# A change to a kernel

A Trainium2 kernel in raw Bass. Each change is traced through the code before it is run; then its result is given, and at the end why.

## The inputs

From the reference program:

~~~python
D_MODEL = 1024
BATCH = 1
SEQ = 512
DEPTH = 1
RET_HEADS = 4
RET_DK = 128
RET_DV = 256
RET_CHUNK = 128
DIFF_HEADS = 4
DIFF_DK = 128
DIFF_DV = 256
Q_BLOCK = 128
ROPE_THETA = 10000.0
N_GROUPS = 4
EXPERTS_PER_GROUP = 8
N_EXPERTS = 32
TOP_K = 2
D_EXPERT = 512
MOE_BLOCK = 128
EPS = 1e-6
RET_QK = 512
RET_V = 1024
DIFF_QK = 1024
DIFF_V = 1024
IN_OFFSETS = (512, 1024, 2048, 3072, 4096, 5120, 6144, 7168)
D_IN = 8192
CHUNK = 64
D_MIX = D_MODEL
ATTN_HEADS = 8
ATTN_KV_HEADS = 2
HEAD_DIM = 64
ATTN_GROUP = ATTN_HEADS // ATTN_KV_HEADS
WINDOW = 128
WIN_CHUNKS = WINDOW // CHUNK
BAND = (WIN_CHUNKS + 1) * CHUNK
D_ATTN = ATTN_HEADS * HEAD_DIM
D_KV = ATTN_KV_HEADS * HEAD_DIM
POOL_WINDOWS = (2, 4, 8, 16)
POOL_GROUPS = len(POOL_WINDOWS)
D_POOL = D_MIX - D_ATTN
POOL_GROUP_DIM = D_POOL // POOL_GROUPS
D_IN_2 = D_ATTN + 2 * D_KV + D_POOL
REL_BUCKETS = 32
REL_MAX_DIST = 128
PEER_KEYS = 128
PEER_EXPERTS = PEER_KEYS * PEER_KEYS
PEER_HEADS = 8
PEER_TOPK = 16
def setup_inputs(seed=0):
    out = dict(first_inputs(seed))
    for name, value in second_inputs(seed + 1).items():
        if name != "x":
            out[name + "_2"] = value
    return out
def setup_inputs(seed=0):
    import zlib
    import numpy as np
    out = dict(_drawn_inputs(seed))
    spreads = {}
    factors = {'lam_q1': 3.571,
     'lam_k1': 4.196,
     'lam_q2': 3.612,
     'lam_k2': 2.946,
     'diff_norm': 4.716,
     'b_router_group': 16.313,
     'b_router_expert': 4.253,
     'norm_final': 2.711,
     'norm1_g_2': 4.753,
     'q_norm_g_2': 8.0,
     'k_norm_g_2': 8.0,
     'attn_sinks_2': 8.0,
     'pool_scale_2': 14.675,
     'norm2_g_2': 64.0,
     'rel_bias_2': 4.399}
    for name, (base, spread) in spreads.items():
        noise = np.random.default_rng([zlib.crc32(name.encode()), seed]).standard_normal(out[name].shape)
        drawn = base * np.exp(spread * noise) if base else spread * noise
        out[name] = __import__('jax').numpy.asarray(drawn.astype(out[name].dtype))
    for name, factor in factors.items():
        out[name] = (out[name] * factor).astype(out[name].dtype)
    return out
~~~

## The kernel

This version passes the check below. Parts that the changes do not touch are left out, as marked.

~~~python
from contextlib import ExitStack
import concourse.bass as bass
from concourse import mybir
F32 = mybir.dt.float32
F32R = mybir.dt.float32r
I32 = mybir.dt.int32
U32 = mybir.dt.uint32
ACT = mybir.ActivationFunctionType
ALU = mybir.AluOpType
AX = mybir.AxisListType
P = 128
T = 512
TT = T // P
D = 1024
DC = D // P
# ... lines 16 to 20 left out
SLAB = 4096
# ... lines 22 to 34 left out
DENSE = T - P
GATE_TOKENS = 32
# ... lines 37 to 40 left out
S_MOE = 22
# ... lines 42 to 51 left out
        self.sem, self.n = sem, 0
# ... lines 53 to 76 left out
        for half in range(2):
# ... lines 78 to 85 left out
        src = m.weights[s] if isinstance(s, int) else m.weights[bass.ds(s, 1)].rearrange("a p n -> (a p) n")
# ... lines 87 to 116 left out
    def _(sp):
        load_halves(m, sp, first + 2, min(last + 3, S_MOE))
    @block.gpsimd
    def _(pool):
        for s in range(first + 1, min(last + 2, S_MOE)):
            pool_low(m, pool, s, 0)
def three_passes(pe, out, w, x, start, stop):
    pe.matmul(out, w[0], x[0], start=start, stop=False)
    pe.matmul(out, w[0], x[1], start=False, stop=False)
    return pe.matmul(out, w[1], x[0], start=False, stop=stop)
# ... lines 127 to 148 left out
def split_acts(m, act, dve, source, high, low, counts, ahead=0):
# ... lines 150 to 159 left out
        block = own.enter_context(nc.Block(no_gpsimd_drain=True))
        first, last = jobs[0][0], jobs[-1][0]
        @block.sync
        def _(sp):
            for s in range(first + 2, min(last + 3, S_WQ)):
                load_halves(m, sp, s, s + 1)
        @block.gpsimd
        def _(pool):
            for s in range(first + 1, min(last + 2, S_WQ)):
                pool_low(m, pool, s, s % 2)
        @block.tensor
        def _(pe):
            if source is not None:
                pe.wait_ge(acts_low, DC)
            for s, acts, _, _, _ in jobs:
                pe_features(m, pe, s, acts)
        @block.scalar
        def _(act):
            if source is not None:
                for k in range(DC):
                    act.activation(jobs[0][1][0][:, k, :], source[:, k, :], ACT.Copy).then_inc(acts_high, 1)
            for s in range(first, min(last + 1, S_WQ - 1)):
                for j in range(4):
                    act_high(m, act, s + 1, j, (s + 1) % 2)
# ... lines 184 to 203 left out
        sb = lambda name, shape, dt=F32: own.enter_context(nc.sbuf_tensor(name, shape, dt))
# ... lines 205 to 233 left out
        block = own.enter_context(nc.Block(no_gpsimd_drain=True))
        d = m.dram
        loads = [(c_row[:, :], d.c.to_broadcast([P, D])), (b_ada[:, :], d.b_ada),
                 (pos[:, :], d.positions.to_broadcast([P, T])), (m.const[:, :], d.const),
                 (m.vec[:, :, :], d.vec), (m.dn[:, :], d.diff_norm), (m.small[:, :], d.small),
                 (m.sinks[:, :], d.sinks.to_broadcast([P, SWA_HEADS])), (rel[:, :], d.rel_bias),
                 (buckets[:, :], d.buckets)]
        loads += [(lam_in[:, i, :], a.to_broadcast([P, P])) for i, a in enumerate(d.lams)]
        @block.sync
        def _(sp):
            for s in range(4):
                if s >= 3:
                    sp.wait_ge(m.ada_used, s - 2)
                sp.dma_start(ada[:, s % 3, :], d.w_ada[s]).then_inc(ada_loaded[s % 3], 16)
            sp.dma_start(m.xT[:, :, :], d.x).then_inc(xin, 16)
            sp.wait_ge(xin, 16)
# ... lines 250 to 271 left out
        def _(pe):
            pe.wait_ge(wide_ready, 1)
            pe.wait_ge(small, 16 * len(loads))
            for h in range(SWA_HEADS):
                if h >= 4:
                    pe.wait_ge(dist_sb, h - 3)
                pe.matmul(m.bank[h % 4][:, 0:VEC], rel_wide[:, h, :], buckets[:, :],
                          start=True, stop=True).then_inc(dist_mm, 1)
# ... lines 280 to 318 left out
    chain = lambda instruction: m.chain(dve, instruction)
# ... lines 320 to 322 left out
def stage_norm(nc, m, name, src, dst, scale, work=None):
    work = dst if work is None else work
    squares, total, root, scaled = m.norm_sems
# ... lines 326 to 328 left out
        rstd = own.enter_context(nc.sbuf_tensor(name + "_rstd", [P, T], F32))
        block = own.enter_context(nc.Block(no_gpsimd_drain=True))
        @block.scalar
        def _(act):
            for k in range(DC):
                act.activation(work[:, k, :], src[:, k, :], ACT.Square).then_inc(squares, 1)
            act.wait_ge(total, n + 1)
            act.activation(rstd[:, :], m.bank[4][:, :], ACT.Sqrt, bias=m.eps[:, :], scale=1.0 / D).then_inc(root, 1)
        @block.tensor
        def _(pe):
            for k in range(DC):
                pe.wait_ge(squares, n * DC + k + 1)
                mm = pe.matmul(m.bank[4][:, :], m.ones, work[:, k, :], start=(k == 0), stop=(k == DC - 1))
            mm.then_inc(total, 1)
        @block.vector
        def _(dve):
            dve.wait_ge(root, n + 1)
            m.chain(dve, dve.reciprocal(rstd[:, :], rstd[:, :]))
            for k in range(DC):
                dve.scalar_tensor_tensor(out=dst[:, k, :], in0=src[:, k, :], scalar=scale[:, k:k + 1],
                                         in1=rstd[:, :], op0=ALU.mult, op1=ALU.mult).then_inc(scaled, 1)
def stage_norm_split(nc, m, name, src, dst, scale, shift=None, first=None):
    squares, total, root, scaled = m.norm_sems
    n = m.norms
    m.norms += 1
    high, low = dst
    with ExitStack() as own:
        rstd = own.enter_context(nc.sbuf_tensor(name + "_rstd", [P, T], F32))
        work = own.enter_context(nc.sbuf_tensor(name + "_work", [P, DC, T], F32))
        rounded = m.sem(name + "_rounded")
        block = own.enter_context(nc.Block(no_gpsimd_drain=True))
        @block.sync
        def _(sp):
            if first is not None:
                load_halves(m, sp, first, first + 2)
        @block.gpsimd
        def _(pool):
            if first is not None:
                pool_low(m, pool, first, 0)
# ... lines 368 to 384 left out
        def _(pe):
            for k in range(DC):
                pe.wait_ge(squares, n * DC + k + 1)
                mm = pe.matmul(m.bank[4][:, :], m.ones, work[:, k, :], start=(k == 0), stop=(k == DC - 1))
            mm.then_inc(total, 1)
# ... lines 390 to 408 left out
        block = own.enter_context(nc.Block(no_gpsimd_drain=True))
        half = P // 2
        split_ahead(m, nc, block, rotated[0][0], values[-1][0])
        @block.tensor
        def _(pe):
            for s, _, _ in rotated:
                pe_features(m, pe, s, acts)
            for s, _ in values:
                pe_tokens(m, pe, s, acts)
        @block.vector
        def _(dve):
            chain = lambda instruction: m.chain(dve, instruction)
            for s, dst, chunk in rotated:
                for j in range(4):
                    m.wait_product(dve, s, j)
                    acc = m.bank[j]
                    dve.tensor_tensor(straight[:, :], acc[:, :], m.rot_cos[:, :], ALU.mult)
                    dve.tensor_tensor(crossed[0:half, :], acc[half:P, :], m.rot_sin[half:P, :], ALU.mult)
                    chain(dve.tensor_tensor(crossed[half:P, :], acc[0:half, :], m.rot_sin[0:half, :], ALU.mult))
                    chain(dve.tensor_tensor(dst[:, chunk + j, :], straight[:, :], crossed[:, :], ALU.add))
                    dve.sem_inc(m.emptied, 1)
        @block.scalar
        def _(act):
            for s, _, _ in rotated:
                for j in range(4):
                    act_high(m, act, s + 1, j, 0)
            m.wait_emptied(act, 4 * len(rotated))
            for s, column in values:
                for j in range(4):
                    act_high(m, act, s + 1, j, 0)
                m.wait_product(act, s, 3)
                for j in range(TT):
                    act.activation(vals[:, j, column:column + 512], m.bank[j][:, :], ACT.Copy).then_inc(m.emptied, 1)
# ... lines 442 to 454 left out
        sb = lambda name, shape: own.enter_context(nc.sbuf_tensor(name, shape, F32))
# ... lines 456 to 462 left out
        block = own.enter_context(nc.Block(no_gpsimd_drain=True))
# ... lines 464 to 467 left out
        def _(sp):
            sp.dma_start(decay[:, :, :], m.dram.decay).then_inc(s.decay, 16)
            sp.wait_ge(s.decay, 16)
# ... lines 471 to 497 left out
        def _(act):
            for h in range(HEADS):
                head_norm_act(m, act, o_banks[h % 2], ss_bank, squares, std, h, s)
# ... lines 501 to 522 left out
    gates = {"times_silu": ACT.Silu, "sigmoid": ACT.Sigmoid}
# ... lines 524 to 528 left out
        block = own.enter_context(nc.Block(no_gpsimd_drain=True))
        tiles = [(job, j) for job in jobs for j in range(4)]
        h0 = m.act_splits
        first, last = jobs[0][0], jobs[-1][0]
# ... lines 533 to 553 left out
        def _(pool):
            for s in range(first + 1, min(last + 2, S_MOE)):
                pool_low(m, pool, s, 0)
        @block.tensor
        def _(pe):
            for s, acts, needed, _, _, _ in jobs:
                if needed:
                    pe.wait_ge(low_count, h0 + needed)
                pe_features(m, pe, s, acts)
# ... lines 563 to 638 left out
        sb = lambda name, shape: own.enter_context(nc.sbuf_tensor(name, shape, F32))
# ... lines 640 to 648 left out
        block = own.enter_context(nc.Block(no_gpsimd_drain=True))
# ... lines 650 to 775 left out
def stage_route(nc, m, xT, hT, scale, shift):
    E = EXPERTS
    squares, total, root, scaled = m.norm_sems
    norm = m.norms
    m.norms += 1
    with ExitStack() as own:
        sb = lambda name, shape, dt=F32: own.enter_context(nc.sbuf_tensor("rt_" + name, shape, dt))
        rstd = sb("rstd", [P, T])
# ... lines 784 to 809 left out
        pair_f, second_f = sb("pair_f", [P, BLOCKS]), sb("second_f", [P, BLOCKS])
# ... lines 811 to 819 stand in the diff
        iota = m.const[:, C_IOTA:C_IOTA + P]
        flat = lambda tile: tile[:, :, :].rearrange("p k t -> p (k t)")
        @block.sync
        def _(sp):
            sp.dma_start(w_r[:, :, :], d.w_router).then_inc(loads, 16)
            sp.dma_start(b_r[:, :], d.b_router.to_broadcast([P, 36])).then_inc(loads, 16)
            load_first_expert(m, sp)
# ... lines 827 to 834 stand in the diff
                if t >= 1:
                    pe.wait_ge(rows_ready, 2 * t)
# ... lines 837 to 871 left out
        def _(act):
            for k in range(DC):
                act.activation(hT[:, k, :], xT[:, k, :], ACT.Square).then_inc(squares, 1)
            act.wait_ge(total, norm + 1)
            act.activation(rstd[:, :], m.bank[4][:, :], ACT.Sqrt, bias=m.eps[:, :], scale=1.0 / D).then_inc(root, 1)
# ... lines 877 to 882 stand in the diff
                for i in range(2):
                    act.wait_ge(turned, 2 * t + i + 1)
                    act.activation(rows[:, t % 2, i * 512:(i + 1) * 512], m.bank[5 + i][:, :], ACT.Copy).then_inc(rows_ready, 1)
            act.wait_ge(gx_ready, 1)
            act.activation(gexp[:, :, :], gexp[:, :, :], ACT.Exp).then_inc(gx_done, 1)
            act.activation(m.pair_w[:, 1, :], m.pair_w[:, 1, :], ACT.Exp).then_inc(gx_done, 1)
        @block.vector
        def _(dve):
# ... lines 891 to 938 left out
            src = over[:, :]
            a = 0
            step = 1
            while step < E:
                dve.tensor_copy(scan[:, a, 0:step], src[:, 0:step])
                chain(dve.tensor_tensor(scan[:, a, step:E], src[:, step:E], src[:, 0:E - step], ALU.add))
                src = scan[:, a, :]
# ... lines 946 to 969 left out
            dve.sem_inc(placed, 1)
# ... lines 971 to 974 left out
            dve.wait_ge(table, 1)
# ... lines 976 to 981 stand in the diff
            chain(dve.tensor_scalar(m.pair_w[:, 0, :], m.pair_w[:, 1, :], 1.0, None, ALU.add))
# ... lines 983 to 985 left out
def stage_experts(nc, m):
    F = 512
    E = EXPERTS
    COUNT = 3 * E
# ... lines 990 to 996 stand in the diff
        hid = sb("hid", [P, F])
# ... lines 998 to 1005 stand in the diff
        block = own.enter_context(nc.Block(no_gpsimd_drain=True))
# ... lines 1007 to 1023 left out
        def slabs_before(p):
            return 4 * (S_MOE + p)
        @block.sync
        def _(sp):
            for p in range(2, COUNT):
                for h in range(2):
                    if p >= 3:
                        sp.wait_ge(m.lows, slabs_before(p - 3) + 2 * h + 2)
                    sp.dma_start(raw(p, h), m.weights[slab_at[p]][:, h * half:(h + 1) * half]).then_inc(m.moe_loaded[p % 3][h], 16)
            e = sp.value_load(m.steer[0:1, 0:1], min_val=0, max_val=EXPERTS - 1)
            for i in range(2):
                sp.wait_ge(m.lows, slabs_before(COUNT + i - 3) + 4)
                sp.dma_start(m.over_w[i], m.weights[bass.ds(e * 3 + (S_MOE + i), 1)].rearrange("a p n -> (a p) n")
                             ).then_inc(m.over_gu[0], 16)
        @block.gpsimd
        def _(pool):
            def gather(i, where, sem):
                pool.indirect_dma_start(
                    out=where, out_offset=None, in_=d.h_rows,
                    in_offset=bass.IndirectOffsetOnAxis(ap=m.tokens[:, i:i + 1], axis=0),
                    bounds_check=T - 1, oob_is_err=False).then_inc(sem, 16)
            def store(i):
                pool.wait_ge(y_sb, 2 * i + 2)
# ... lines 1047 to 1056 stand in the diff
            for i in range(2):
                gather(E + i, m.over_x[:, i, :], m.over_x_in[i])
# ... lines 1059 to 1064 left out
        def _(pe):
# ... lines 1066 to 1079 left out
            def into_hidden(i, p, bank, h):
                pe.wait_ge(m.lows, slabs_before(p) + 2 * h + 2)
                for k in range(4 * h, 4 * h + 4):
                    at, cols = slice(k * P, (k + 1) * P), slice(k * F, (k + 1) * F)
# ... lines 1084 to 1098 left out
            def down(i):
# ... lines 1100 to 1103 left out
                for k in range(4):
                    if k % 2 == 0:
                        pe.wait_ge(m.lows, slabs_before(p) + k + 2)
                    for n in range(2):
                        at, cols = slice(k * P, (k + 1) * P), slice(k * D + n * F, k * D + (n + 1) * F)
# ... lines 1109 to 1126 left out
        def _(act):
            def highs(p):
                if p >= 2:
                    act.wait_ge(m.products, slabs_before(p - 1))
                for h in range(2):
                    wait_raw(act, p, h)
                    act.activation(m.high[:, p % 2, h * half:(h + 1) * half], raw(p, h), ACT.Copy).then_inc(m.highs, 2)
            def turned(i):
# ... lines 1135 to 1144 left out
            def hidden(i):
                act.wait_ge(hidt_mm, i + 1)
                if i >= 1:
                    act.wait_ge(m.products, slabs_before(at_down(i - 1) + 1))
                act.activation(hid_high[:, :], m.bank[6][:, :], ACT.Copy).then_inc(hidt_high, 1)
            def out(i):
                if i >= 2:
                    act.wait_ge(y_out[i % 2], 16 * (i // 2))
                act.wait_ge(m.products, slabs_before(at_down(i) + 1))
# ... lines 1154 to 1160 stand in the diff
            for i in range(E):
                if i + 1 < E:
                    highs(at_gate(i + 1))
# ... lines 1164 to 1174 left out
        def _(dve):
            def low(p, h):
                part = slice(h * half, (h + 1) * half)
                dve.wait_ge(m.highs, slabs_before(p) + 2 * h + 2)
                dve.tensor_tensor(m.low[:, p % 2, part], raw(p, h), m.high[:, p % 2, part].bitcast(F32),
                                  ALU.subtract).then_inc(m.lows, 2)
            def turned(i):
# ... lines 1182 to 1186 left out
            def hidden(i):
                dve.wait_ge(gated, i + 1)
                dve.wait_ge(m.products, slabs_before(at_up(i) + 1))
                if i >= 1:
                    dve.wait_ge(hidt_mm, i)
                dve.tensor_tensor(hid[:, :], gate[:, :], m.bank[1][:, :], ALU.mult).then_inc(hid_ready, 1)
# ... lines 1193 to 1205 stand in the diff
            for i in range(E):
                if i + 1 < E:
                    low(at_gate(i + 1), 0)
                    low(at_gate(i + 1), 1)
                hidden(i)
                low(at_down(i), 0)
# ... lines 1212 to 1218 left out
def stage_combine(nc, m, xT):
    with ExitStack() as own:
        rows = own.enter_context(nc.sbuf_tensor("cmb_rows", [P, 2, 2, D], F32))
        arrived = [m.sem(f"cmb_in{i}") for i in range(2)]
        mixed, turned, added = (m.sem(f"cmb_{v}") for v in ("mixed", "turned", "added"))
        block = own.enter_context(nc.Block(no_gpsimd_drain=True))
        @block.sync
        def _(sp):
            for t in range(TT):
                if t >= 2:
                    sp.wait_ge(turned, 2 * (t - 1))
                for k in range(2):
                    first = k * T + t * P
                    sp.dma_start(rows[:, t % 2, k, :], m.dram.y_rows[first:first + P, :]).then_inc(arrived[t % 2], 16)
# ... lines 1233 to 1252 left out
        def _(pe):
            for t in range(TT):
                pe.wait_ge(mixed, t + 1)
                if t >= 2:
                    pe.wait_ge(added, DC * (t - 1))
                for k in range(DC):
                    mm = pe.transpose(m.bank[2 * (t % 2) + k // 4][:, (k % 4) * P:(k % 4 + 1) * P],
                                      rows[:, t % 2, 0, k * P:(k + 1) * P], m.ident)
                    if k % 4 == 3:
                        mm.then_inc(turned, 1)
# ... lines 1263 to 1265 left out
        sb = lambda name, shape: own.enter_context(nc.sbuf_tensor("in2_" + name, shape, F32))
# ... lines 1267 to 1271 left out
        block = own.enter_context(nc.Block(no_gpsimd_drain=True))
        heads = [(S_IN2, j) for j in range(4)] + [(S_IN2 + 2, 0)]
        @block.sync
        def _(sp):
            load_halves(m, sp, S_IN2 + 2, S_IN2 + 5)
        @block.gpsimd
        def _(pool):
            for s in range(S_IN2 + 1, S_IN2 + 4):
                pool_low(m, pool, s, s % 2)
# ... lines 1281 to 1357 left out
def stage_window(nc, m, qT, kT, vals, d_pool, cat):
    with ExitStack() as own:
        sb = lambda name, shape: own.enter_context(nc.sbuf_tensor("swa_" + name, shape, F32))
# ... lines 1361 to 1368 left out
        loads, scores, shifted, exped, probs, turned, turned_sb, out_ready, out_sb, sinks_e, pooled, scored = (
            m.sem(f"swa_{v}") for v in ("loads", "scores", "shifted", "exped", "probs", "turned", "turned_sb", "out",
                                        "out_sb", "sinks", "pooled", "scored"))
        block = own.enter_context(nc.Block(no_gpsimd_drain=True))
        d = m.dram
        @block.sync
        def _(sp):
            for h in range(H):
                sp.dma_start(bias[:, h, :], d.bias_band[h]).then_inc(loads, 16)
            sp.dma_start(pool_w[:, :, :], d.pool_w).then_inc(loads, 16)
            sp.wait_ge(loads, 16 * (H + 1))
# ... lines 1380 to 1425 left out
        def _(act):
# ... lines 1427 to 1434 left out
            for u, (t, half) in enumerate(units):
                if u + 1 < len(units):
                    exponents(u + 1)
                first = first_key(t) // P
# ... lines 1439 to 1487 left out
def stage_peer(nc, m, h, xT):
    H, K, N = PH, TOPK, PK
    RING, ROWS_AHEAD = 4, 5
# ... lines 1491 to 1497 stand in the diff
    ADD_AT = 4
    QUADS = GATE_TOKENS // 4
    high_in, low_in = h
    d = m.dram
    iota = m.const[:, C_IOTA:C_IOTA + P]
    squares, total, root, scaled = m.norm_sems
# ... lines 1504 to 1511 left out
    with ExitStack() as own:
        sb = lambda name, shape, dt=F32: own.enter_context(nc.sbuf_tensor("pe_" + name, shape, dt))
        raw = sb("raw", [P, RING, D])
        high = sb("high", [P, RING, D], F32R)
        low = sb("low", [P, RING, D], F32R)
        with ExitStack() as part:
            pb = lambda name, shape, dt=F32: part.enter_context(nc.sbuf_tensor("pe_" + name, shape, dt))
            work, rstd = pb("work", [P, DC, T]), pb("rstd", [P, T])
        with ExitStack() as part:
            pb = lambda name, shape, dt=F32: part.enter_context(nc.sbuf_tensor("pe_" + name, shape, dt))
            sc = pb("sc", [P, TT, 2 * H, N])
        with ExitStack() as part:
            pb = lambda name, shape, dt=F32: part.enter_context(nc.sbuf_tensor("pe_" + name, shape, dt))
            gt = pb("gt", [P, 2, DENSE // GATE_TOKENS, 8, GATE_TOKENS])
            coef = pb("coef", [P, 4, DENSE])
        table = sb("table", [P, 2, N, GATE_TOKENS])
# ... lines 1528 to 1537 left out
        rows = sb("rows", [P, ROWS_AHEAD, D])
        with ExitStack() as part:
            pb = lambda name, shape, dt=F32: part.enter_context(nc.sbuf_tensor("pe_" + name, shape, dt))
# ... lines 1541 to 1550 left out
        row_gate, row_act, row_coef = sb("row_gate", [P, N]), sb("row_act", [P, N]), sb("row_coef", [P, N])
        e_turned = sb("e_turned", [P, 3, DENSE])
        gl = sb("gl", [P, 2, 4, DENSE])
# ... lines 1554 to 1557 left out
        (highs, lows_pool, lows_dve, done, bank_free, rounded, h_lows, keys_in, q_ready, scored, score_sb, ranked, placed,
         exp_ready, exp_done, turned, turned_sb, row_mm, row_sb, hot_ready, gated, gates_mm, gates_sb, dots, acted,
         weighed, adds, summed, coef_ready, coef_highs, coef_lows, out_ready, stored) = (
            m.sem(f"pe_{x}") for x in (
                "highs", "lows_pool", "lows_dve", "done", "bank_free", "rounded", "h_lows", "keys_in", "q_ready", "scored",
                "score_sb", "ranked", "placed", "exp_ready", "exp_done", "turned", "turned_sb", "row_mm", "row_sb",
                "hot_ready", "gated", "gates_mm", "gates_sb", "dots", "acted", "weighed", "adds", "summed", "coef_ready",
                "coef_highs", "coef_lows", "out_ready", "stored"))
        done_out = m.sem("pe_done_out")
# ... lines 1567 to 1572 stand in the diff
            else:
                engine.wait_ge(lows_dve, g + 1 - BY_POOL)
        @block.sync
        def _(sp):
            for g in range(CHUNKS):
                if g >= RING:
                    wait_low(sp, g - RING)
# ... lines 1580 to 1586 stand in the diff
            for k in range(DC):
                sp.wait_ge(done_out, k + 1)
                sp.dma_start(d.out[:, k, :], xT[:, k, :]).then_inc(stored, 16)
            sp.wait_ge(stored, 16 * DC)
        @block.gpsimd
        def _(pool):
# ... lines 1593 to 1597 left out
            for r in range(2 * N):
# ... lines 1599 to 1605 left out
                pool.indirect_dma_start(
                    out=rows[:, r % ROWS_AHEAD, :], out_offset=None, in_=d.u_rows if r < N else d.v_rows,
                    in_offset=bass.IndirectOffsetOnAxis(ap=place[:, k:k + 1], axis=0)).then_inc(row_in[r % ROWS_AHEAD], 16)
        @block.tensor
        def _(pe):
            def features(g, first, width):
                slot = g % RING
                wait_low(pe, g)
                if g >= 3:
                    pe.wait_ge(bank_free, g - 2)
                for k in range(DC):
                    at = slice(k * P, (k + 1) * P)
                    mm = three_passes(pe, m.bank[g % 3][:, 0:width], [high[:, slot, at], low[:, slot, at]],
                                      [high_in[:, k, first:T], low_in[:, k, first:T]], k == 0, k == DC - 1)
                mm.then_inc(done, 1)
# ... lines 1621 to 1635 left out
            def gates(b):
# ... lines 1637 to 1644 left out
                    mm.then_inc(gates_mm, 1)
            for k in range(DC):
# ... lines 1647 to 1655 stand in the diff
                        pe.matmul(out, high_in[:, k, 0:P].bitcast(F32), m.ident, start=True, stop=False)
                        mm = pe.matmul(out, low_in[:, k, 0:P].bitcast(F32), m.ident, start=False, stop=True)
# ... lines 1658 to 1662 left out
            for u in range(N):
                features(U0 + u, P, DENSE)
# ... lines 1665 to 1676 stand in the diff
                slot = g % RING
# ... lines 1678 to 1685 stand in the diff
                        mm.then_inc(out_ready, 1)
                if v < N - 1:
                    mm.then_inc(done, 1)
# ... lines 1689 to 1693 left out
        def _(act):
# ... lines 1695 to 1709 left out
            def table_out_of(b):
                for quad in (2 * b, 2 * b + 1):
                    block_of, at = quad // QUADS, quad % QUADS
                    if at == 0 and block_of >= 2:
                        act.wait_ge(table_out[block_of % 2], 16 * (block_of // 2))
                    act.wait_ge(gates_mm, quad + 1)
                    act.activation(table[:, block_of % 2, :, 4 * at:4 * at + 4].rearrange("p e c -> p c e"),
                                   m.bank[3 + quad % 4][:, :].rearrange("p (c e) -> p c e", e=N), ACT.Copy).then_inc(gates_sb, 1)
# ... lines 1718 to 1733 stand in the diff
                    act.wait_ge(done, V0 + 4 * (n - 1))
                act.activation(coef_high[n % 2], coef[:, :, :], ACT.Copy).then_inc(coef_highs, 1)
            for k in range(DC):
                act.activation(work[:, k, :], xT[:, k, :], ACT.Square).then_inc(squares, 1)
# ... lines 1738 to 1757 left out
            for u in range(N):
                g, n, j = U0 + u, u // 4, u % 4
                act.wait_ge(done, g + 1)
                if j == 0 and n >= 2:
# ... lines 1762 to 1778 stand in the diff
                while mult < BATCHES and batch_at(mult) + 1 <= u:
                    gate_batch(mult)
                    mult += 1
# ... lines 1782 to 1795 stand in the diff
                    coef_round(n + 1)
                if n + 3 < N // 4:
                    bring(n + 3)
                for j in range(4):
                    if V0 + 4 * n + j + RING < CHUNKS:
                        split(V0 + 4 * n + j + RING)
        @block.vector
        def _(dve):
# ... lines 1804 to 1879 left out
            def hots(b):
# ... lines 1881 to 1886 left out
                for i in range(2):
                    last = dve.tensor_tensor(hot[:, b % 2, i, :, :], bcast(iota, 1, HOT),
# ... lines 1889 to 1895 left out
            def add_row(k):
# ... lines 1897 to 1901 left out
                else:
                    dve.wait_ge(adds, k - 1)
                    dve.scalar_tensor_tensor(out=sums[:, k % 2, :], in0=rows[:, slot, :], scalar=row_coef[:, k:k + 1],
                                             in1=sums[:, k % 2, :], op0=ALU.mult, op1=ALU.add).then_inc(adds, 1)
            def product(n):
# ... lines 1907 to 1913 stand in the diff
            def coef_rest(n):
                dve.wait_ge(coef_highs, n + 1)
                dve.tensor_tensor(coef_low[n % 2], coef[:, :, :], coef_high[n % 2].bitcast(F32), ALU.subtract
# ... lines 1917 to 1928 stand in the diff
            dve.wait_ge(row_sb, 1)
# ... lines 1930 to 1949 stand in the diff
                    take(V0 + v + 3)
# ... lines 1951 to 1961 left out
def stage_overflow(nc, m):
    F = 512
    with ExitStack() as own:
        sb = lambda name, shape, dt=F32: own.enter_context(nc.sbuf_tensor("ov_" + name, shape, dt))
        xT = sb("xT", [P, D])
# ... lines 1967 to 1972 left out
        x, x_in, gu_in = m.over_x, m.over_x_in, m.over_gu
        down_in = [m.sem(f"ov_down{i}") for i in range(2)]
        xt_mm, xt_sb, gu, gated, hid_ready, hidt_mm, hidt_sb, y_mm, y_sb, y_out = (
            m.sem(f"ov_{v}") for v in ("xt_mm", "xt_sb", "gu", "gated", "hid", "hidt_mm", "hidt_sb", "y_mm", "y_sb", "y_out"))
        block = own.enter_context(nc.Block(no_gpsimd_drain=True))
# ... lines 1978 to 2079 left out
def program(nc, d):
    with ExitStack() as ctx:
# ... lines 2082 to 2085 left out
        m.sem = lambda name: nc.alloc_semaphore(name=name)
        keep = lambda name, shape, dt=F32: ctx.enter_context(nc.sbuf_tensor(name, shape, dt))
        m.psum = ctx.enter_context(nc.psum_tensor("psum", [P, 8, 512], F32))
        m.bank = [m.psum[:, i, :] for i in range(8)]
        m.tile_final, m.finals = held("tile_final"), 0
        m.acts_high, m.acts_low, m.act_splits = held("acts_high"), held("acts_low"), 0
        m.half_loaded = [held(f"half_loaded{i}") for i in range(4)]
        m.highs, m.lows = held("slab_highs"), held("slab_lows")
        m.products = held("products")
        m.chain = Chain(held("vector_order"))
        m.emptied, m.emptied_after = held("banks_emptied"), 0
        m.gate_ready, m.gate_used, m.gates = held("gate_ready"), held("gate_used"), 0
# ... lines 2098 to 2103 left out
        m.before = m.const[:, C_BEFORE:C_BEFORE + P]
        m.vec = keep("vec", [P, 5, DC])
# ... lines 2106 to 2114 left out
        m.tokens = keep("tokens", [P, BLOCKS], I32)
# ... lines 2116 to 2118 left out
        m.xT = keep("xT", [P, DC, T])
        xT = m.xT
        before_stages = nc.snapshot_sems()
        with ExitStack() as first:
# ... lines 2123 to 2152 left out
            with ExitStack() as parts:
                do = [parts.enter_context(nc.sbuf_tensor(name, [P, DC, T], F32R)) for name in ("do_high", "do_low")]
                other = parts.enter_context(nc.sbuf_tensor("diff_gate", [P, DC, T], F32))
                stage_linear(nc, m, "mix_out", [
# ... lines 2157 to 2159 left out
                    (S_OUT, h, 2 * DC, "add_scaled", (xT, 0, m.mod[:, 16:24]), None),
                    (S_OUT + 1, h, 2 * DC, "add_scaled", (xT, 4, m.mod[:, 16:24]), None)], source=(roT, do[0], do[1]))
        block_one = ctx.enter_context(ExitStack())
# ... lines 2163 to 2175 stand in the diff
        block_one.close()
# ... lines 2177 to 2179 left out
        with ExitStack() as second:
# ... lines 2181 to 2186 left out
            with ExitStack() as attention:
# ... lines 2188 to 2190 left out
                with ExitStack() as pool:
                    poolT = pool.enter_context(nc.sbuf_tensor("pooled", [P, 4, T], F32))
# ... lines 2193 to 2290 left out
    d.h_rows = scratch("h_rows", (T, D))
    d.y_rows = scratch("y_rows", (2 * T, D))
    d.gelu = scratch("gelu_rows", (PK // 4, P, 4, DENSE))
    d.gates = scratch("gates_rows", (DENSE // GATE_TOKENS, P, PK, GATE_TOKENS))
# ... lines 2295 to 2300 left out
~~~

## The check

Each version is built for the chip and then run in the instruction-level simulator with its race detector on. The run must end, and the outputs must be finite and agree with the reference within bounds. A version can fail by a data race, a semaphore race, a deadlock, NaN or inf, wrong values, a read of memory that it has not written, or a refusal by the build. The simulator fills memory that was never written with NaN and refuses most reads of bytes that still belong to an earlier tile.

## Change 1, to the kernel above

~~~diff
--- before.py
+++ after.py
@@ -811,9 +811,9 @@
         whose = sb("whose", [P, 2, 8])
         whose_t = sb("whose_t", [P, 8, E])
         rows = sb("rows", [P, 2, D])
-        loads, shifted, lg, gx_ready, gx_done, hot_ready, ranked, placed, table, turned, rows_ready = (
+        loads, shifted, lg, gx_ready, gx_done, hot_ready, ranked, placed, table, turned, rows_ready, cleared, named = (
             m.sem(f"rt_{x}") for x in ("loads", "shifted", "lg", "gx_ready", "gx_done", "hot", "ranked", "placed", "table",
-                                       "turned", "rows"))
+                                       "turned", "rows", "cleared", "named"))
         rows_out = [m.sem(f"rt_rows_out{i}") for i in range(2)]
         block = own.enter_context(nc.Block(no_gpsimd_drain=True))
         d = m.dram
@@ -827,8 +827,24 @@
             for t in range(TT):
                 sp.wait_ge(rows_ready, 2 * (t + 1))
                 sp.dma_start(d.h_rows[t * P:(t + 1) * P, :], rows[:, t % 2, :]).then_inc(rows_out[t % 2], 16)
+        @block.gpsimd
+        def _(pool):
+            pool.memset(m.moe_x[:, :, :], 0.0).then_inc(cleared, 1)
+            pool.memset(m.over_x[:, :, :], 0.0).then_inc(cleared, 1)
+            half = SLAB // 2
+            for h in range(2):
+                pool.wait_ge(m.highs, 4 * S_MOE + 2 * h + 2)
+                pool.tensor_tensor(m.low[:, 0, h * half:(h + 1) * half], m.half_slab[:, h, :],
+                                   m.high[:, 0, h * half:(h + 1) * half].bitcast(F32), ALU.subtract).then_inc(m.lows, 2)
+            pool.wait_ge(cleared, 2)
             for i in range(2):
-                sp.wait_ge(rows_out[i], 16 * TT // 2)
+                pool.wait_ge(rows_out[i], 16 * TT // 2)
+            pool.wait_ge(named, 1)
+            for i in range(2):
+                pool.indirect_dma_start(
+                    out=m.moe_x[:, i, :], out_offset=None, in_=d.h_rows,
+                    in_offset=bass.IndirectOffsetOnAxis(ap=m.tokens[:, i:i + 1], axis=0),
+                    bounds_check=T - 1, oob_is_err=False).then_inc(m.moe_x_in[i], 16)
         @block.tensor
         def _(pe):
             def turn(t):
@@ -877,6 +893,10 @@
             for k in range(DC):
                 act.wait_ge(scaled, norm * DC + k + 1)
                 act.activation(hT[:, k, :], hT[:, k, :], ACT.Identity, bias=shift[:, k:k + 1]).then_inc(shifted, 1)
+            half = SLAB // 2
+            for h in range(2):
+                act.wait_ge(m.half_loaded[h], 16 + 16 * S_MOE)
+                act.activation(m.high[:, 0, h * half:(h + 1) * half], m.half_slab[:, h, :], ACT.Copy).then_inc(m.highs, 2)
             for t in range(TT):
                 if t >= 2:
                     act.wait_ge(rows_out[t % 2], 16 * (t // 2))
@@ -976,6 +996,7 @@
             chain(dve.tensor_scalar(pair_f[:, :], m.bank[4][:, 0:BLOCKS], float(2 * T), None, ALU.add))
             chain(dve.tensor_scalar(second_f[:, :], pair_f[:, :], float(T), float(T), ALU.is_ge, ALU.mult))
             chain(dve.tensor_tensor(m.tokens[:, :], pair_f[:, :], second_f[:, :], ALU.subtract))
+            dve.sem_inc(named, 1)
             chain(dve.tensor_copy(m.pairs[:, :], pair_f[:, :]))
             dve.wait_ge(gx_done, 2)
             chain(dve.tensor_reduce(gsum[:, :], gexp[:, :, :], AX.X, ALU.add))
@@ -990,7 +1011,7 @@
     half = SLAB // 2
     with ExitStack() as own:
         sb = lambda name, shape, dt=F32: own.enter_context(nc.sbuf_tensor("moe_" + name, shape, dt))
-        x = sb("x", [P, 2, D])
+        x, x_in = m.moe_x, m.moe_x_in
         x_high = sb("x_high", [P, 2, D], F32R)
         x_low = sb("x_low", [P, 2, D], F32R)
         gate = sb("gate", [P, F])
@@ -998,8 +1019,6 @@
         hid_high = sb("hid_high", [P, F], F32R)
         hid_low = sb("hid_low", [P, F], F32R)
         y = sb("y", [P, 2, D])
-        named = m.sem("moe_named")
-        x_in = [m.sem(f"moe_x{i}") for i in range(2)]
         y_out = [m.sem(f"moe_y{i}") for i in range(2)]
         xt_mm, xt_high, xt_low, gated, hid_ready, hidt_mm, hidt_high, hidt_low, y_sb = (
             m.sem(f"moe_{v}") for v in ("xt_mm", "xt_high", "xt_low", "gated", "hid", "hidt_mm", "hidt_high", "hidt_low", "y_sb"))
@@ -1047,10 +1066,8 @@
                 pool.indirect_dma_start(
                     out=d.y_rows, out_offset=bass.IndirectOffsetOnAxis(ap=m.pairs[:, i:i + 1], axis=0),
                     in_=y[:, i % 2, :], in_offset=None, bounds_check=2 * T - 1, oob_is_err=False).then_inc(y_out[i % 2], 16)
-            pool.wait_ge(named, 1)
-            for i in range(E):
-                if i >= 2:
-                    pool.wait_ge(xt_mm, 2 * (i - 1))
+            for i in range(2, E):
+                pool.wait_ge(xt_mm, 2 * (i - 1))
                 gather(i, x[:, i % 2, :], x_in[i % 2])
                 if i >= 3:
                     store(i - 3)
@@ -1154,7 +1171,6 @@
                 for n in range(2):
                     act.activation(y[:, i % 2, n * F:(n + 1) * F], m.bank[2 + n][:, :], ACT.Copy).then_inc(y_sb, 1)
             turned(0)
-            highs(0)
             turned(1)
             highs(1)
             silu(0)
@@ -1193,13 +1209,7 @@
             def hidden_low(i):
                 dve.wait_ge(hidt_high, i + 1)
                 dve.tensor_tensor(hid_low[:, :], m.bank[6][:, :], hid_high[:, :].bitcast(F32), ALU.subtract).then_inc(hidt_low, 1)
-            chain = lambda instruction: m.chain(dve, instruction)
-            dve.memset(x[:, :, :], 0.0)
-            chain(dve.memset(m.over_x[:, :, :], 0.0))
-            dve.sem_inc(named, 1)
             turned(0)
-            low(0, 0)
-            low(0, 1)
             turned(1)
             low(1, 0)
             low(1, 1)
@@ -1491,7 +1501,8 @@
     U0, V0 = 16, 16 + N
     CHUNKS = V0 + N
     BY_POOL = U0 + 40
-    RANK = 9
+    RANK, LATER = 10, 5
+    SLABS = N // 4
     HOT, BATCHES = 8, DENSE // 8
     HOT_AT = 38
     DOT_AT = 42
@@ -1567,6 +1578,8 @@
         gl_out, gl_in, gt_in, table_out = ([m.sem(f"pe_{x}{i}") for i in range(2)] for x in ("gl_out", "gl_in", "gt_in", "table_out"))
         row_in = [m.sem(f"pe_row{i}") for i in range(ROWS_AHEAD)]
         block = own.enter_context(nc.Block(no_gpsimd_drain=True))
+        def v_slab(n):
+            return (n + SLABS - 2) % SLABS
         def wait_low(engine, g):
             if g < BY_POOL:
                 engine.wait_ge(lows_pool, g + 1)
@@ -1580,7 +1593,8 @@
                 if g < V0:
                     src = m.weights[S_WQ + g // 4][:, (g % 4) * D:(g % 4 + 1) * D]
                 else:
-                    src = d.v_rows[(g - V0) * P:(g - V0 + 1) * P, :]
+                    first = 4 * v_slab((g - V0) // 4) + g % 4
+                    src = d.v_rows[first * P:(first + 1) * P, :]
                 sp.dma_start(raw[:, g % RING, :], src).then_inc(raw_in[g % RING], 16)
                 if g == RING - 1:
                     sp.dma_start(subkeys[:, :, :], d.subkeys).then_inc(keys_in, 16)
@@ -1647,9 +1661,19 @@
                 pe.wait_ge(squares, norm * DC + k + 1)
                 mm = pe.matmul(m.bank[5][:, :], m.ones, work[:, k, :], start=(k == 0), stop=(k == DC - 1))
             mm.then_inc(total, 1)
-            pe.wait_ge(h_lows, DC)
+            for g in range(3):
+                wait_low(pe, g)
+            for k in range(DC):
+                at = slice(k * P, (k + 1) * P)
+                pe.wait_ge(h_lows, k + 1)
+                for g in range(3):
+                    mm = three_passes(pe, m.bank[g][:, :], [high[:, g, at], low[:, g, at]],
+                                      [high_in[:, k, :], low_in[:, k, :]], k == 0, k == DC - 1)
+                    if k == DC - 1:
+                        mm.then_inc(done, 1)
             for g in range(U0):
-                features(g, 0, T)
+                if g >= 3:
+                    features(g, 0, T)
                 if g == 0:
                     for k in range(DC):
                         out = m.bank[6 + k // 4][:, (k % 4) * P:(k % 4 + 1) * P]
@@ -1665,12 +1689,11 @@
                 if u == 0:
                     scores(U0 - 1)
                 for t in range(1, TT):
-                    if u == RANK * (t + 1) + 2:
+                    if u == RANK * (t + 1) + LATER:
                         turn(t)
                 while batch < BATCHES and batch_at(batch) + 2 <= u:
                     gates(batch)
                     batch += 1
-            pe.wait_ge(bank_free, V0)
             pe.wait_ge(gates_sb, 2 * BATCHES)
             for v in range(N):
                 g, n, j = V0 + v, v // 4, v % 4
@@ -1678,8 +1701,10 @@
                 wait_low(pe, g)
                 if j == 0:
                     pe.wait_ge(coef_lows, n + 1)
-                for k in range(DC):
+                for k in (3, 4, 5, 6, 7, 0, 1, 2) if v == 0 else range(DC):
                     at = slice(k * P, (k + 1) * P)
+                    if v == 0 and k == 0:
+                        pe.wait_ge(bank_free, V0)
                     mm = three_passes(pe, m.bank[k][:, P:T], [high[:, slot, at], low[:, slot, at]],
                                       [coef_high[n % 2][:, j, :], coef_low[n % 2][:, j, :]], v == 0, v == N - 1)
                     if v == N - 1:
@@ -1718,16 +1743,17 @@
                     if at == QUADS - 1:
                         act.wait_ge(gates_sb, quad + 1)
                         act.dma_start(d.gates[block_of], table[:, block_of % 2, :, :]).then_inc(table_out[block_of % 2], 16)
+            def bring_gates(n):
+                pair, first = n // 2, 4 * v_slab(n)
+                if pair >= 2:
+                    act.wait_ge(coef_ready, 2 * pair - 2)
+                act.dma_start(gt[:, pair % 2, :, :, :], d.gates[:, :, first:first + 8, :].rearrange("b p e t -> p b e t")
+                              ).then_inc(gt_in[pair % 2], 16)
             def bring(n):
-                if n >= 2:
-                    act.wait_ge(coef_ready, n - 1)
-                act.dma_start(gl[:, n % 2, :, :], d.gelu[n]).then_inc(gl_in[n % 2], 16)
+                act.wait_ge(coef_ready, n - 1)
+                act.dma_start(gl[:, n % 2, :, :], d.gelu[v_slab(n)]).then_inc(gl_in[n % 2], 16)
                 if n % 2 == 0:
-                    pair = n // 2
-                    if pair >= 2:
-                        act.wait_ge(coef_ready, 2 * pair - 2)
-                    act.dma_start(gt[:, pair % 2, :, :, :], d.gates[:, :, 4 * n:4 * n + 8, :].rearrange("b p e t -> p b e t")
-                                  ).then_inc(gt_in[pair % 2], 16)
+                    bring_gates(n)
             def coef_round(n):
                 act.wait_ge(coef_ready, n + 1)
                 if n >= 2:
@@ -1762,17 +1788,23 @@
                     act.wait_ge(gl_out[n % 2], 16 * (n // 2))
                 act.activation(gl[:, n % 2, j, :], m.bank[g % 3][:, 0:DENSE], ACT.Gelu).then_inc(bank_free, 1)
                 split(g + RING)
-                if j == 3:
+                if j == 3 and n < SLABS - 2:
                     act.wait_ge(bank_free, g + 1)
                     act.dma_start(d.gelu[n], gl[:, n % 2, :, :]).then_inc(gl_out[n % 2], 16)
+                if u == N - 12:
+                    for i in range(2):
+                        act.wait_ge(table_out[i], 16 * (DENSE // GATE_TOKENS) // 2)
+                    bring_gates(0)
+                if u == N - 2:
+                    coef_round(0)
                 if u == 0:
                     score_out(U0 - 1)
                 for t in range(TT):
-                    if u == RANK * t + 6:
+                    if u == RANK * t + 7:
                         act.wait_ge(exp_ready, t + 1)
                         act.activation(best[:, :, :], best[:, :, :], ACT.Exp).then_inc(exp_done, 1)
                 for t in range(1, TT):
-                    if u == RANK * (t + 1) + 2:
+                    if u == RANK * (t + 1) + LATER:
                         act.wait_ge(turned, t)
                         act.activation(e_turned[:, :, (t - 1) * P:t * P], m.bank[7][:, 0:3 * P].rearrange("p (i q) -> p i q", q=P),
                                        ACT.Copy).then_inc(turned_sb, 1)
@@ -1782,14 +1814,10 @@
                 while out < BATCHES and batch_at(out) + 2 <= u:
                     table_out_of(out)
                     out += 1
-            for i in range(2):
-                act.wait_ge(gl_out[i], 16 * N // 8)
-                act.wait_ge(table_out[i], 16 * (DENSE // GATE_TOKENS) // 2)
-            bring(0)
-            bring(1)
             act.wait_ge(dots, N)
             act.activation(row_act[:, :], row_act[:, :], ACT.Gelu).then_inc(acted, 1)
-            coef_round(0)
+            for i in range(2):
+                act.wait_ge(gl_out[i], 16 * (SLABS - 2) // 2)
             bring(2)
             for n in range(N // 4):
                 if n + 1 < N // 4:
@@ -1907,7 +1935,10 @@
                 tokens = lambda ap: ap.rearrange("p c (b t) -> p c b t", t=GATE_TOKENS)
                 if n >= 1:
                     dve.wait_ge(coef_lows, n)
-                dve.wait_ge(gl_in[n % 2], 16 * (n // 2 + 1))
+                if n < 2:
+                    dve.wait_ge(bank_free, V0 - 4 + 4 * n)
+                else:
+                    dve.wait_ge(gl_in[n % 2], 16 * (n // 2))
                 dve.wait_ge(gt_in[n // 2 % 2], 16 * (n // 4 + 1))
                 half = gt[:, n // 2 % 2, :, 4 * (n % 2):4 * (n % 2) + 4, :].rearrange("p b c t -> p c b t")
                 dve.tensor_tensor(tokens(coef[:, :, :]), tokens(gl[:, n % 2, :, :]), half, ALU.mult).then_inc(coef_ready, 1)
@@ -1917,12 +1948,14 @@
                                   ).then_inc(coef_lows, 1)
             dve.wait_ge(root, norm + 1)
             chain(dve.reciprocal(rstd[:, :], rstd[:, :]))
-            for k in range(DC):
-                dve.scalar_tensor_tensor(out=work[:, k, :], in0=xT[:, k, :], scalar=m.vec[:, 4, k:k + 1],
-                                         in1=rstd[:, :], op0=ALU.mult, op1=ALU.mult).then_inc(scaled, 1)
-            for k in range(DC):
-                dve.wait_ge(rounded, k + 1)
-                dve.tensor_tensor(low_in[:, k, :], work[:, k, :], high_in[:, k, :].bitcast(F32), ALU.subtract).then_inc(h_lows, 1)
+            for k in range(DC + 2):
+                if k < DC:
+                    dve.scalar_tensor_tensor(out=work[:, k, :], in0=xT[:, k, :], scalar=m.vec[:, 4, k:k + 1],
+                                             in1=rstd[:, :], op0=ALU.mult, op1=ALU.mult).then_inc(scaled, 1)
+                if k >= 2:
+                    dve.wait_ge(rounded, k - 1)
+                    dve.tensor_tensor(low_in[:, k - 2, :], work[:, k - 2, :], high_in[:, k - 2, :].bitcast(F32),
+                                      ALU.subtract).then_inc(h_lows, 1)
             for n in range(2 * H):
                 first_rank(n)
             batch = row = 0
@@ -1930,20 +1963,23 @@
             for u in range(N):
                 if U0 + u + 3 >= BY_POOL:
                     take(U0 + u + 3)
-                if u < RANK * TT:
+                if u < RANK * TT and u % RANK < 9:
                     second_rank(u // RANK, u % RANK)
                 while batch < BATCHES and batch_at(batch) <= u:
                     hots(batch)
                     batch += 1
+                if u == N - 3:
+                    product(0)
+                if u == N - 1:
+                    coef_rest(0)
                 while row < dots_by(u):
                     dot(row)
                     row += 1
-            product(0)
-            coef_rest(0)
-            dve.wait_ge(acted, 1)
-            chain(dve.tensor_tensor(row_coef[:, :], row_act[:, :], row_gate[:, :], ALU.mult))
             row = 0
             for v in range(N):
+                if v == ADD_AT:
+                    dve.wait_ge(acted, 1)
+                    chain(dve.tensor_tensor(row_coef[:, :], row_act[:, :], row_gate[:, :], ALU.mult))
                 if v % 4 == 0 and v // 4 + 1 < N // 4:
                     product(v // 4 + 1)
                 if V0 + v + 3 < CHUNKS:
@@ -2163,13 +2199,17 @@
         m.half_slab = block_one.enter_context(nc.sbuf_tensor("half_slab_moe", [P, 4, SLAB // 2], F32))
         m.high, m.low = (block_one.enter_context(nc.sbuf_tensor(name, [P, 2, SLAB], F32R)) for name in ("slab_high_moe", "slab_low_moe"))
         hT = block_one.enter_context(nc.sbuf_tensor("hT", [P, DC, T], F32))
+        m.over_x = block_one.enter_context(nc.sbuf_tensor("over_x", [P, 2, D], F32))
+        tokens_of = block_one.enter_context(ExitStack())
+        m.moe_x = tokens_of.enter_context(nc.sbuf_tensor("moe_x", [P, 2, D], F32))
+        m.moe_x_in = [m.sem(f"moe_x{i}") for i in range(2)]
         stage_route(nc, m, xT, hT, m.scale[:, 1, :], m.mod[:, 24:32])
-        m.over_x = block_one.enter_context(nc.sbuf_tensor("over_x", [P, 2, D], F32))
         m.spare_slab = hT[:, :, :].rearrange("p c t -> p (c t)")
         m.over_w = [m.half_slab[:, 2 * i:2 * i + 2, :].rearrange("p a n -> p (a n)") for i in range(2)]
         m.moe_loaded = [[m.sem(f"moe_loaded{i}_{h}") for h in range(2)] for i in range(3)]
         m.over_gu, m.over_x_in = [[m.sem(f"over_{x}{i}") for i in range(2)] for x in ("gu", "x")]
         stage_experts(nc, m)
+        tokens_of.close()
         stage_overflow(nc, m)
         stage_combine(nc, m, xT)
         stage_norm(nc, m, "norm_final", xT, xT, m.vec[:, 2, :], work=hT)
~~~

### Trace

1. Hunks in order.
- Route names `cleared`, `named`. A new gpsimd body clears `m.moe_x` and `m.over_x`, makes `m.low[:, 0]` for slab `S_MOE`, and gathers experts 0 and 1. The sp wait on `rows_out` moves there.
- Route act rounds slab 22 into `m.high[:, 0]`. Route dve adds `sem_inc(named, 1)`.
- Experts: `x, x_in` come from `m`. Gathers 0 and 1, `highs(0)`, `low(0, *)`, the memsets and `named` go.
- Peer: `RANK` 9 to 10, `LATER` 5, `SLABS` 32, slabs rotated by `v_slab`, and `raw` sources follow.
- Peer PE: chunks 0 to 2 interleave over banks 0 to 2, turns move, and the first V chunk visits banks 3 to 7 first.
- Peer act: `bring_gates`, an early `coef_round(0)`, and slabs 30 and 31 stay in `gl`.
- Peer dve: `product(0)`, `coef_rest(0)` and `low_in` come earlier; `row_coef` comes later.
- Program: `over_x`, `moe_x` and `moe_x_in` are made before route, and `tokens_of.close()` follows experts.

2. Are the gathers in route fed? The pool waits `cleared` 2, then `rows_out[i]` at 16*4//2 = 32, so all four row blocks are in `d.h_rows`. It then waits `named`, raised after the chained write of `m.tokens`. `bounds_check=T - 1` skips unused rows, which hold the memset's zeros. `x_in[0]` and `x_in[1]` reach 16 here. Experts continues at i=2 with `xt_mm` >= 2, the old wait for that trip; i=3 waits 4 and does `store(0)`; the last trip keeps its old values. The zeroes in `over_x` precede its later gather on the same queue, behind `cleared`. Closed.

3. Is slab 22 split once, in the right slot? `m.highs` goes from 88 to 90 to 92, the pool waits 88+2h+2 and raises `m.lows` by the same steps. Experts' dve then starts at slab 23, whose `slabs_before(1)+2` is 94. The removed `highs(0)` and `low(0, h)` wrote the same bytes with the same totals. The GpSimd subtract has only SBUF operands, which the Trainium skill's GPSIMD page allows.

4. Can `act.wait_ge(m.half_loaded[h], 16 + 16 * S_MOE)` be met? The value is 368. With one 16 per half on four half slots, even slabs 0 to 22 would give 192; with 32 per earlier half and 16 for the first expert, 11*32+16 = 368. The bodies of `load_halves`, `load_first_expert` and `wait_raw` are left out, so neither reading is shown. This stays an open point.

5. Does the removed `chain` in experts leave a user? The printed dve lines have none; lines 1212 to 1218 are left out. Space: route gains 16 KiB, but experts, with x (8 KiB), x_high, x_low, y and four F-wide tiles, about 40 KiB, holds more than route's visible tiles plus `moe_x`. `tokens_of` closes before overflow, in stack order.

6. Interleaved first chunks. PE waits `wait_low` for 0, 1, 2, then `h_lows` k+1, and each bank gets its own start at k=0 and stop at k=7. `done` rises in order 1, 2, 3. Banks 0 to 2 are separate, so no group clears another's bits. The dve loop waits `rounded` >= k-1 for index k-2: at k=2 it waits 1 and reads work 0, at k=9 it waits 8 and reads work 7. Rounding of k-2 itself follows its `scaled`, so the read of `work` is ordered.

7. Rank timing. `second_rank` runs u = 0..8, 10..18, 20..28, 30..38. The exps stand at 7, 17, 27, 37 and the turns at 25, 35, 45 on PE and act alike. At u=37 act has already issued `split(57)`, so dve's `take(57)` at u=38 is not held by the exp wait. Could `hots(0)` near `HOT_AT` = 38 need the turn at 45? Tokens of the third block first occur at batch 32, so a wait per block is met. A wait for all three at batch 0 would block `take(61)` (dve u=42), which PE needs at u=45. The waits in `hots`, lines 1881 to 1886, are left out.

8. Rotation. `v_slab(0)` = 30, `v_slab(1)` = 31, `v_slab(2)` = 0, `v_slab(31)` = 29. V0 = 144 is a multiple of 4, so `raw` row chunks are 120 to 127, then 0 to 119. Gates for pair 0 start at 120, pair 1 at 0, pair 15 at 112. The `gelu` index is the same, so factors agree.

9. Slabs kept in `gl`. Slab 30 is u = 120..123, slot 0, and `bank_free` reaches 140 = V0-4; slab 31 is slot 1 and 144. `product(0)` and `product(1)` wait exactly these. Act's slot waits at n=30 and 31 are 16*15 = 240, met by 15 stores each. `bring(2)` waits `coef_ready` 1 and `gl_out` 240 before overwriting slot 0 and reading `d.gelu[0]`; `gl_in[0]` is then 16 = 16*(2//2). The last, n=31, waits 240 after 15 loads. Closed by these counts.

10. `gt` and `coef` lie in a released part, so `table` may share their bytes: 24576+6144 = 30720 against 32768. At u=116 act waits both `table_out` at 96, all 12 blocks, before `bring_gates(0)`; `product(0)` writes `coef` after `gt_in[0]`. Memory order closes. The wait needs every `table_out_of` issued by u=115, and `batch_at` is left out; a spacing of 1.5 chunks ends at 108+2.

11. Early coefficients. dve at u=125 takes chunk 144, whose split act issued at u=124, then runs `product(0)`. Act at u=126 waits `coef_ready` 1. dve at u=127 waits `coef_highs` 1. No cycle. The bytes behind `coef_high[0]` and `coef_low[0]` are set in left out lines; PE still reads `high_in` at that time, so an alias there would race, and none is printed.

12. First V chunk. `gates_sb` 96 frees banks 3 to 6, and act's bank 7 copies precede the last of those in act's queue. `bank_free` 144 stands before k=0, so banks 0, 1, 2 are read out first. The last matmul, k=2, raises `done` after all eight. `coef_lows` 1 comes from `coef_rest(0)`. Act's `acted` needs only `dots`; dve takes it at v=4, after `product(1)` at v=0, whose `bank_free`, `gt_in` and `coef_lows` 1 are already due. `row_coef` is written at the top of v=4, the value `ADD_AT` names; the call of `add_row` is left out.

13. No printed line yields a fault. The open points are unseen: the 368 of step 4, the waits in `hots`, `batch_at`, and where the coefficient views lie. The first three would hang, the last would race. The riskiest new access is the `gt` load over `table`, closed by the two `table_out` waits at u = N-12. The forecast is a pass, with a hang as the main alternative.

Verdict before the run: it passes the check (chance of passing: 66 in 100).

### Result

The version failed with a semaphore race.

~~~text
SemaphoreRace: DVE (I-9904) increments semaphore 108:slab_lows from 92 to 94 and is not ordered after SP (I-5153)'s wait for it >= 92, which can be met by Pool (I-4798) (incremented it to 92) and also by this update: on hardware the wait may pass after either.
~~~

## Trying a fix

The message names DVE's raise of `slab_lows` (`m.lows`) from 92 to 94, SP's wait for 92 and Pool's raise to 92. Since `4 * S_MOE` is 88, the new Pool subtracts in `stage_route` give 90 and 92. SP waits for 92 in `stage_experts` at p=3, h=1; DVE's `low(1, 0)` gives 94. The change removed DVE's `low(0, 0)` and `low(0, 1)`. `low(1, 0)` waits only for `m.highs` 94, raised by Act independently of Pool's second subtract. Its completion is awaited neither by Pool's gathers nor at block exit (`no_gpsimd_drain=True`). DVE must therefore follow Pool's raise to 92. A wait before `low(1, 0)` supplies exactly that; one on SP would not hold DVE. Every later printed `m.lows` raise in experts is DVE's own, so one wait covers this handover.

~~~diff
--- before.py
+++ after.py
@@ -1212,4 +1212,5 @@
             turned(0)
             turned(1)
+            dve.wait_ge(m.lows, slabs_before(0) + 4)
             low(1, 0)
             low(1, 1)
~~~

`slabs_before(0) + 4` is 92, reached by Pool alone, so every DVE raise follows the increments that the waits for 90 and 92 counted. Pool's subtracts need only `m.highs` 90 and 92 from route's Act, and nothing in experts, so the new wait closes no cycle. No memory is added. The main risk is a second fault hidden behind this one, in the peer stage's left-out `hots`, `batch_at` or coefficient views. Chance of passing: 75 in 100.

The patched version passed the check.

The run confirms that the fault is gone and that the check found no other; the patched version was not run on a chip. The patch cures the fault: DVE's raise now follows both of Pool's. It gives up only an overlap of `low(1, 0)` with Pool's second subtract, and no part of the change. The try's "must therefore follow" is stricter than the rule: a DVE raise ordered after every wait that it could meet would be safe too. No other printed place needs the same wait. The run tested all hunks together, so none is proven alone.

## Why change 1 failed

A wait for a count is safe against an increment that it did not count, but that could meet it in place of one that it counted, only when that increment is ordered after the wait, or after the increments that the wait counted. DVE's first raise was ordered after neither.

If it landed while Pool stood one step short, the counter would show the awaited value with half 1 of slab 22 unfinished. SP could then reload that half, and the wait in PE's `into_hidden` could pass too.

Before the change `low(0, 0)` and `low(0, 1)` ran on DVE ahead of `low(1, 0)`, so one engine raised the counter in order from 88 on. Pool's place in its own queue gives no such order: the Trainium skill's GPSIMD page says that completion gates only what waits on the instruction's semaphore.

On a chip the same early pass is possible, but Pool's waits on `rows_out` and `named` before the gathers leave it much time; not run.

The trace in hindsight. Step 3 went wrong. It noted that the pool raises `m.lows` "by the same steps" and that DVE then starts at `slabs_before(1)+2`, 94, and closed on equal totals. That 94 is DVE's wait on `m.highs`, not on `m.lows`. What held DVE's +2 behind Pool's was never asked.

The printed code gave the cue: `highs(1)` skips `act.wait_ge(m.products, slabs_before(p - 1))` because p is below 2, so that Act count does not wait, through `m.products`, for the completion of Pool's subtracts either.

Step 2 checked the gathers' own feeds, but their place behind the subtracts does not show the subtracts finished. The open points in step 13 did not fail: the patched version keeps those lines, including the wait for 368, and passed the check. Step 13's "No printed line yields a fault" was false, since it rested on step 3, and its main alternative, a hang, was not the failure that came.

To carry over. When a change moves some increments of a counted semaphore to another engine, check that the next engine's raise is ordered after the increments that each earlier wait counts, by a wait on that counter or on something that follows them, or after the waits that it could meet; matching totals do not order two writers.
